# A change to a kernel

A Trainium2 kernel in raw Bass. Each change is traced through the code before it is run; then its result is given, and at the end why.

## The inputs

From the reference program:

~~~python
D_MODEL = 1024
BATCH = 1
SEQ = 256
DEPTH = 1
DEC_BATCH = 8
DEC_SEQ = 8
PAST_LEN = 2048
PAGE_SIZE = 128
D_CONV = D_MODEL // 2
CONV_WIDTH = 31
DN_HEADS = 4
DN_HEAD_DIM = 128
DN_WIDTH = DN_HEADS * DN_HEAD_DIM
SHORT_WIDTH = 4
DELTA_CHUNK = 64
N_EXPERTS = 32
TOP_K = 4
D_FF = D_MODEL
SWIGLU_LIMIT = 7.0
SWIGLU_ALPHA = 1.702
MOE_BLOCK = 128
EPS = 1e-6
D_IN = 2 * D_CONV + 4 * DN_WIDTH + 2 * DN_HEADS + 2 * D_MODEL
kernel_name = "hybrid_conformer_conv_gated_deltanet_moe_step"
_drawn_inputs = setup_inputs
def setup_inputs(seed: int = 0) -> dict:
    key = jax.random.key(seed)
    ks = jax.random.split(key, 32)
    f32 = jnp.float32
    def nrm(k, shape, scale):
        return jax.random.normal(k, shape, f32) * scale
    dt = jnp.exp(jax.random.uniform(ks[12], (DEPTH, DN_HEADS), f32)
                 * (np.log(0.1) - np.log(0.001)) + np.log(0.001))
    dt_bias = dt + jnp.log(-jnp.expm1(-dt))
    return {
        'x_prompt': nrm(ks[0], (BATCH, SEQ, D_MODEL), 1.0),
        'x_sample': nrm(ks[1], (DEC_BATCH, DEC_SEQ, D_MODEL), 1.0),
        'state_conv': nrm(ks[2], (DEPTH, DEC_BATCH, CONV_WIDTH - 1, D_CONV), 0.5),
        'state_short_conv': nrm(ks[3], (DEPTH, DEC_BATCH, SHORT_WIDTH - 1, 3 * DN_WIDTH), 1.0),
        'state_delta': nrm(ks[4], (DEPTH, DEC_BATCH, DN_HEADS, DN_HEAD_DIM, DN_HEAD_DIM), 0.05),
        'norm1_g': 1.0 + nrm(ks[5], (DEPTH, D_MODEL), 0.02),
        'w_in': nrm(ks[6], (DEPTH, D_MODEL, D_IN), D_MODEL ** -0.5),
        'conv_dw_w': nrm(ks[7], (DEPTH, CONV_WIDTH, D_CONV), CONV_WIDTH ** -0.5),
        'conv_dw_b': nrm(ks[8], (DEPTH, D_CONV), 0.02),
        'conv_ln_g': 1.0 + nrm(ks[9], (DEPTH, D_CONV), 0.02),
        'conv_ln_b': nrm(ks[10], (DEPTH, D_CONV), 0.02),
        'w_conv_out': nrm(ks[11], (DEPTH, D_CONV, D_MODEL), D_CONV ** -0.5),
        'short_conv_w': nrm(ks[13], (DEPTH, SHORT_WIDTH, 3 * DN_WIDTH), SHORT_WIDTH ** -0.5),
        'a_log': jnp.log(jax.random.uniform(ks[14], (DEPTH, DN_HEADS), f32, 1.0, 16.0)),
        'dt_bias': dt_bias,
        'delta_norm_g': 1.0 + nrm(ks[15], (DEPTH, DN_HEAD_DIM), 0.02),
        'w_delta_out': nrm(ks[16], (DEPTH, DN_WIDTH, D_MODEL), DN_WIDTH ** -0.5),
        'w_merge_out': nrm(ks[17], (DEPTH, D_MODEL, D_MODEL), D_MODEL ** -0.5),
        'norm2_g': 1.0 + nrm(ks[18], (DEPTH, D_MODEL), 0.02),
        'router_w': nrm(ks[19], (DEPTH, D_MODEL, N_EXPERTS), D_MODEL ** -0.5),
        'router_b': nrm(ks[20], (DEPTH, N_EXPERTS), 0.01),
        'w_gate_up': nrm(ks[21], (DEPTH, N_EXPERTS, D_MODEL, 2 * D_FF), D_MODEL ** -0.5),
        'b_gate_up': nrm(ks[22], (DEPTH, N_EXPERTS, 2 * D_FF), 0.01),
        'w_down': nrm(ks[23], (DEPTH, N_EXPERTS, D_FF, D_MODEL), D_FF ** -0.5),
        'b_down': nrm(ks[24], (DEPTH, N_EXPERTS, D_MODEL), 0.01),
        'final_norm_g': 1.0 + nrm(ks[25], (D_MODEL,), 0.02),
    }
def setup_inputs(seed=0):
    import zlib
    import numpy as np
    out = dict(_drawn_inputs(seed))
    spreads = {}
    factors = {'b_gate_up': 8.0, 'b_down': 8.0, 'final_norm_g': 2.796}
    for name, (base, spread) in spreads.items():
        noise = np.random.default_rng([zlib.crc32(name.encode()), seed]).standard_normal(out[name].shape)
        drawn = base * np.exp(spread * noise) if base else spread * noise
        out[name] = __import__('jax').numpy.asarray(drawn.astype(out[name].dtype))
    for name, factor in factors.items():
        out[name] = (out[name] * factor).astype(out[name].dtype)
    return out
~~~

## The kernel

This version passes the check below. Parts that the changes do not touch are left out, as marked.

~~~python
from contextlib import ExitStack
import numpy as np
import concourse.bass as bass
from concourse import mybir
ALU = mybir.AluOpType
ACT = mybir.ActivationFunctionType
F32 = mybir.dt.float32
I32 = mybir.dt.int32
U32 = mybir.dt.uint32
P = 128
D = 1024
KD = D // P
NP, NSEQ, TS = 256, 8, 8
NS = NSEQ * TS
N = NP + NS
TILES = [(0, 128), (128, 128), (256, 64)]
NT = len(TILES)
# ... lines 18 to 20 left out
H = 4
E = 32
SLOTS = 64
LATE = 32
LATER = (N - SLOTS) // LATE
EPS = 1e-6
# ... lines 27 to 32 stand in the diff
CEXT, SEXT = CPW + NSEQ * CSW, SPW + NSEQ * SSW
LEVELS = 7
SAMPLE_LEVELS = 3
Q_SCALE = P ** -0.5
BIAS_BANKS = [(6, 7), (4, 5)]
# ... lines 38 to 71 left out
class Steps:
    def __init__(self, sem, base=0):
        self.sem, self.base, self.n = sem, base, 0
    def done(self, instruction):
        instruction.then_inc(self.sem, 1)
        self.n += 1
    def wait(self, engine):
        engine.wait_ge(self.sem, self.base + self.n)
def hybrid_step(nc, xT, x_prompt, x_sample, w_main, w_ab, params, consts, conv_state, short_state,
# ... lines 81 to 83 left out
    with ExitStack() as ctx:
        made = {}
        def sem(name):
            if name not in made:
                made[name] = ctx.enter_context(nc.semaphore(name))
            return made[name]
        SIZE = 53200
        arena = ctx.enter_context(nc.sbuf_tensor("arena", [P, SIZE], F32))
        ps = ctx.enter_context(nc.psum_tensor("ps", [P, 8, 512], F32))
        def region(at, *shape):
            n = int(np.prod(shape))
            assert at + n <= SIZE, (at, shape)
            v = arena[:, at:at + n]
            if len(shape) == 1:
                return v
            names = "abcd"[:len(shape)]
            return v.rearrange(f"p ({' '.join(names)}) -> p {' '.join(names)}",
                               **{m: s for m, s in zip(names[1:], shape[1:])})
# ... lines 102 to 109 left out
        xs = take(NT, D)
        con_at = at[0]
        ident = take(P)
# ... lines 113 to 115 left out
        stat, stat_y, stat_t = take(NT), take(NT), take(NT)
# ... lines 117 to 130 left out
        gates = take(NT, E + 1)
# ... lines 132 to 136 left out
        def rows(t):
            return slice(0, P) if t < 2 else slice(P - NS, P)
# ... lines 139 to 143 left out
        hT = region(6656, KD, N)
# ... lines 145 to 169 left out
        s_decay = early(H, NSEQ)
        sm = early(NT, 8)
        ekl = early(NT, H)
# ... lines 173 to 211 stand in the diff
        def prm(name):
            o, w = PAR[name]
            return par[:, o:o + w]
        ones, cid = cst("ones"), cst("ident")
        levels = cst("levels").rearrange("p (l n) -> p l n", l=LEVELS)
        qT, kT, vT = qkv[:, 0:H], qkv[:, H:2 * H], qkv[:, 2 * H:3 * H]
# ... lines 218 to 223 left out
        def heads(b, rows, n):
            return ps[0:rows, b, :].rearrange("p (h n) -> p h n", h=H)[:, :, 0:n]
        def over(a, rows, *shape):
            return a.to_broadcast([rows, *shape])
        def tok(t):
            return slice(TILES[t][0], TILES[t][0] + TILES[t][1])
        block = ctx.enter_context(nc.Block())
        @block.sync
        def _(sp):
            sp.dma_start(x_fm, xT).then_inc(sem("ld_xT"), 16)
# ... lines 234 to 260 stand in the diff
                    sp.dma_start(gu[p][:, 2 * r:2 * r + 2], w_gate_up[bass.ds(e, 1), 2 * r * P:2 * (r + 1) * P, :]
                                 .rearrange("o (k p) n -> p (o k) n", p=P)).then_inc(sem(f"ld_gu{p}_{r}"), 16)
# ... lines 263 to 267 left out
            sp.wait_ge(sem("s_s_done"), H)
            sp.dma_start(bg, b_gate_up).then_inc(sem("ld_bg"), 16)
            for name, value in FRONT_STORES:
                sp.wait_ge(sem(name), value)
            load_gu(0, 0)
# ... lines 273 to 278 stand in the diff
            def released(e):
                sp.wait_ge(sem("y_mm"), e + 1)
                later = sp.value_load(flags[0:1, bass.ds(e * LATER, 1)], min_val=0, max_val=1)
                with sp.If(later):
                    with sp.Fori(0, LATER) as b:
                        f = sp.value_load(flags[0:1, bass.ds(e * LATER + b, 1)], min_val=0, max_val=1)
                        with sp.If(f):
                            sp.reg_add(blocks, blocks, 1)
                    sp.wait_ge(sem("late_y_mm"), sp.snap(blocks))
                    sp.sem_inc(sem("late_released"), 1)
            with sp.Fori(0, E // 2 - 1) as i:
                for p in range(2):
                    released(2 * i + p)
                    load_dn(2 * i + (p + 1))
# ... lines 293 to 300 stand in the diff
            pool.memset(cext[:, :, 0:CW - 1], 0.0).then_inc(sem("zeros"), 1)
# ... lines 302 to 306 left out
            pool.dma_start(xs[:, 0:2], x_prompt.rearrange("(t p) n -> p t n", p=P)).then_inc(sem("ld_x"), 16)
            pool.dma_start(xs[0:NS, 2], x_sample).then_inc(sem("ld_x"), 16)
            pool.dma_start(wco, w_conv_out.rearrange("(k p) n -> p k n", p=P)).then_inc(sem("ld_wco"), 16)
            pool.wait_ge(sem("glu"), 2 * CC)
            pool.wait_ge(sem("ld_hist"), 16 * (CC + NSEQ))
# ... lines 312 to 314 left out
            pool.wait_ge(sem("u_evac"), Z0)
# ... lines 316 to 329 stand in the diff
        def _(act):
            def root(y, v, count):
                act.wait_ge(sem("root_in"), count)
                act.activation(y, v, ACT.Sqrt).then_inc(sem("root_out"), 1)
            act.dma_start(par, params).then_inc(sem("ld_par"), 16)
            act.dma_start(con, consts).then_inc(sem("ld_con"), 16)
            act.dma_start(ident, consts[:, CON["ident"][0]:CON["ident"][0] + P]).then_inc(sem("ld_con"), 16)
# ... lines 337 to 340 left out
            root(rb_y, rb, 1)
# ... lines 342 to 348 stand in the diff
                    act.activation(csq[:, c - VAL0], src, ACT.Copy).then_inc(sem("u_evac"), 1)
                elif c < Z0:
                    act.activation(qext[:, c - Q0, SW - 1:SPW], src[:, 0:NP], ACT.Copy)
                    act.activation(qext_s[:, c - Q0, :, SW - 1:], seqs(src), ACT.Copy).then_inc(sem("u_evac"), 1)
                elif c < GA0:
                    act.activation(zs[:, c - Z0], src, ACT.Silu).then_inc(sem("u_evac"), 1)
                elif c < GB0:
                    act.activation(sgA[:, c - GA0], src, ACT.Sigmoid).then_inc(sem("u_evac"), 1)
                else:
                    act.activation(sgB[:, c - GB0], src, ACT.Sigmoid).then_inc(sem("u_evac"), 1)
            for c in range(MEAN_AT + 1):
                evacuate(c)
            act.wait_ge(sem("c_centred"), 1)
            act.activation(csq, cacc, ACT.Square).then_inc(sem("c_squared"), 1)
# ... lines 363 to 374 stand in the diff
            act.activation(x_fm, qkv[:, 0:2 * H], ACT.Square).then_inc(sem("qkv_act"), 1)
            act.wait_ge(sem("ld_par"), 16)
            act.activation(prm("a_log"), prm("a_log"), ACT.Exp).then_inc(sem("decay_act"), 1)
            root(head_y, head_ss, 3)
            act.wait_ge(sem("sp_in"), 1)
            act.activation(t2, t2, ACT.Exp, scale=-1.0).then_inc(sem("decay_act"), 1)
# ... lines 381 to 388 stand in the diff
                if t == 0:
                    act.wait_ge(sem("co_done"), 1)
                act.activation(eg[:, :, tok(t)], heads(0, P, n), ACT.Exp).then_inc(sem("eg_ready"), 1)
                act.wait_ge(sem("d_pre"), t + 1)
                act.activation(dT[0:n, :, tok(t)], dT[0:n, :, tok(t)], ACT.Exp).then_inc(sem("d_exp"), 1)
                act.wait_ge(sem("ekl_pre"), t + 1)
                act.activation(ekl[0:n, t], ekl[0:n, t], ACT.Exp).then_inc(sem("ekl_ready"), 1)
                act.wait_ge(sem("at_mm"), t + 1)
                act.activation(vb[0:n, t], heads(6, n, P), ACT.Copy).then_inc(sem("vb_ready"), 1)
            for t in range(NT):
                n = TILES[t][1]
                act.wait_ge(sem(f"inv_umm{t}"), 1)
                act.activation(tI[0:n, t, :, 0:n], heads(2 * t, n, n), ACT.Copy).then_inc(sem(f"inv_u{t}"), 1)
            for l in range(1, LEVELS):
                for t in range(NT):
                    if t == 2 and l >= SAMPLE_LEVELS:
                        continue
                    n = TILES[t][1]
                    act.wait_ge(sem(f"inv_umm{t}"), l + 1)
# ... lines 408 to 413 stand in the diff
            act.activation(oT[:, :, P:2 * P], heads(7, P, P), ACT.Copy).then_inc(sem("o_copied"), 1)
            act.wait_ge(sem("x_mm"), 1)
            act.wait_ge(sem("w2_read"), 1)
            xv = ps[:, 2, :].rearrange("p (h s a t) -> p h s a t", h=H, s=NSEQ, a=2)
# ... lines 418 to 421 left out
            act.activation(osq, oT, ACT.Square).then_inc(sem("o_squared"), 1)
            root(head_y, head_ss, 4)
            def square_x(t):
                n = TILES[t][1]
                act.wait_ge(sem("x2_done"), 2 * t + 2)
                if t:
                    act.wait_ge(sem("x2_ss"), t)
                act.activation(junk[0:n], xs[0:n, t], ACT.Square,
                               accum_out=stat[0:n, t:t + 1]).then_inc(sem("x2_ss"), 1)
                root(stat_y[0:n, t:t + 1], stat[0:n, t:t + 1], 5 + t)
            def exp_top(t):
                r = rows(t)
                act.wait_ge(sem("top_ready"), t + 1)
                act.activation(top[r, t, 0:4], top[r, t, 0:4], ACT.Exp,
                               bias=rsm[r, t:t + 1], accum_out=rsm[r, 4 + t:5 + t]).then_inc(sem("top_exp"), 1)
# ... lines 437 to 439 left out
            square_x(2)
# ... lines 441 to 449 stand in the diff
            act.activation(xt, ps[:, 3, :], ACT.Copy).then_inc(sem("xt_ready"), 1)
            act.wait_ge(sem("routed"), 1)
            with act.Fori(0, E // 2) as i:
                for p in range(2):
# ... lines 454 to 458 left out
                    act.activation(xt, ps[:, 3, :], ACT.Copy).then_inc(sem("xt_ready"), 1)
                    act.wait_ge(sem("t_mm"), e + 1)
                    act.activation(actT, heads(0, P, P), ACT.Copy).then_inc(sem("gt_ready"), 1)
                    if p:
                        act.activation(gT, ps[:, 1, 0:N], ACT.Copy).then_inc(sem("gt_ready"), 1)
                    act.wait_ge(sem("y_mm"), e + 1)
                    act.activation(ysb[SLOTS * p:SLOTS * (p + 1), 0], ps[0:SLOTS, 2, :], ACT.Copy)
                    act.activation(ysb[SLOTS * p:SLOTS * (p + 1), 1], ps[SLOTS:P, 2, :],
                                   ACT.Copy).then_inc(sem("y_ready"), 1)
                    later = act.value_load(flags[0:1, bass.ds(e * LATER, 1)], min_val=0, max_val=1)
                    with act.If(later):
                        with act.Fori(0, LATER) as b:
                            f = act.value_load(flags[0:1, bass.ds(e * LATER + b, 1)], min_val=0, max_val=1)
                            with act.If(f):
                                m = act.snap(blocks)
                                act.wait_ge(sem("late_x_gathered"), m + 1)
                                act.activation(xt[0:2 * LATE], ps[0:2 * LATE, 3, :],
                                               ACT.Copy).then_inc(sem("late_xt_ready"), 1)
# ... lines 477 to 480 left out
                                act.activation(actT[:, :, 0:2 * LATE], heads(1, P, 2 * LATE), ACT.Copy)
                                act.activation(late_g, ps[0:2 * LATE, 4, 0:N], ACT.Copy).then_inc(sem("late_gt_ready"), 1)
# ... lines 483 to 494 stand in the diff
                for t in range(NT):
                    for h in range(count):
                        c = 2 * H * t + h
                        i = pe.matmul(ps[0:TILES[t][1], bank, c:c + 1], squares[:, h, tok(t)], ones[:, 0:1],
# ... lines 499 to 512 left out
            def project(j, first=False):
                for k in range(KD):
                    if first:
                        pe.wait_ge(sem("h_ready"), k + 1)
                    i = pe.matmul(ps[:, j, 0:N], wring[:, j, k], hT[:, k], start=(k == 0), stop=(k == KD - 1))
                i.then_inc(sem("u_mm"), 1)
            def project_ring(c):
                for j in range(RING):
                    pe.wait_ge(sem(f"ld_w{j}"), 16 * (c // RING) + 16)
                    pe.wait_ge(sem("u_evac"), c + (j - RING + 1))
                    project(j)
            for j in range(RING):
                pe.wait_ge(sem(f"ld_w{j}"), 16)
                project(j, first=(j == 0))
            with pe.Fori(1, MEAN_AT // RING) as i:
                for j in range(RING):
                    pe.wait_ge(sem(f"ld_w{j}"), 16 * i + 16)
                    pe.wait_ge(sem("u_evac"), RING * i + (j - RING + 1))
# ... lines 531 to 544 left out
            for m in range(KD):
                if m < 4:
                    pe.wait_ge(sem("u_evac"), MEAN_AT + RING + m + 1)
                else:
                    pe.wait_ge(sem("co_evac"), m - 3)
# ... lines 550 to 556 left out
            for t in range(NT):
                n = TILES[t][1]
                for k in range(KD):
# ... lines 560 to 571 stand in the diff
            pe.wait_ge(sem("qk_norm"), 2)
            pe.wait_ge(sem("g_ready"), 1)
            pe.wait_ge(sem("decay_act"), 4)
            pe.wait_ge(sem("co_evac"), KD)
            for t in range(NT):
                n = TILES[t][1]
# ... lines 578 to 605 stand in the diff
                    n = TILES[t][1]
# ... lines 607 to 614 left out
                for t in range(NT):
# ... lines 616 to 619 left out
                    for h in range(H):
                        i = pe.matmul(heads(2 * t + 1, n, n)[:, h], u_sb[0:n, t, h, 0:n], tT[0:n, t, h, 0:n],
                                      start=True, stop=True)
                    for h in range(H):
# ... lines 624 to 629 stand in the diff
                i = pe.matmul(heads(6, P, P)[:, h], tT[:, 0, h], vb[:, 0, h], start=True, stop=True)
# ... lines 631 to 678 left out
            head_squares(H, osq, 0, sem("on_mm"))
            pe.wait_ge(sem("head_root"), 2)
            spread_heads(0, H, sem("on_mm"))
            pe.wait_ge(sem("og_ready"), 1)
            pe.wait_ge(sem("ld_wdo"), 16)
# ... lines 684 to 689 left out
                i.then_inc(sem("do_mm"), 1)
# ... lines 691 to 704 left out
                    pe.wait_ge(sem("s_s_done"), h)
# ... lines 706 to 722 left out
            pe.wait_ge(sem("ld_wm"), 32)
# ... lines 724 to 733 left out
            pe.wait_ge(sem("x2_done"), 2)
# ... lines 735 to 738 left out
            pe.wait_ge(sem("x2_done"), 4)
            route(1)
            turn_h2(2)
# ... lines 742 to 774 stand in the diff
                    for c in range(2):
                        m = pe.matmul(ps[slots * c:slots * (c + 1), 3, :], pk[rows(t), t, 0:slots],
# ... lines 777 to 814 left out
            pe.wait_ge(sem("ld_bg"), 16)
# ... lines 816 to 822 stand in the diff
                    e = 2 * i + p
# ... lines 824 to 828 left out
                    if p == 0:
                        pe.wait_ge(sem("y_ready"), e + 1)
                        combine(0, *pair, sem("c_mm"))
                        combine(1, *pair, sem("c_mm"))
# ... lines 833 to 841 left out
                    if p == 0:
                        pe.wait_ge(sem("added"), 6 * i + 2)
                        combine(2, *pair, sem("c_mm"))
# ... lines 845 to 869 left out
            pe.wait_ge(sem("y_ready"), E + 1)
            combine(0, *pair, sem("c_mm"))
            combine(1, *pair, sem("c_mm"))
            pe.wait_ge(sem("added"), 3 * E + 2)
            combine(2, *pair, sem("c_mm"))
        @block.vector
        def _(dve):
# ... lines 877 to 880 left out
            tt, ts, stt, cp = dve.tensor_tensor, dve.tensor_scalar, dve.scalar_tensor_tensor, dve.tensor_copy
            def root(y, v, temp, count):
                dve.wait_ge(sem("root_out"), count)
                link(dve.reciprocal(y, y))
                link(tt(temp, y, y, ALU.mult))
                link(stt(out=temp, in0=temp, scalar=-0.5, in1=v, op0=ALU.mult, op1=ALU.mult))
                link(stt(out=y, in0=temp, scalar=1.5, in1=y, op0=ALU.add, op1=ALU.mult))
            def head_sums(n, bank, scale):
                for r, t in ((P, slice(0, 2)), (NS, slice(2, 3))):
                    src = ps[0:r, bank, 2 * H * t.start:2 * H * t.stop].rearrange("p (t n) -> p t n", n=2 * H)
# ... lines 891 to 893 left out
                i.then_inc(sem("root_in"), 1)
# ... lines 895 to 900 left out
            ts(rb, ps[:, 4, 0:N], 1.0 / D, EPS, ALU.mult, ALU.add).then_inc(sem("root_in"), 1)
# ... lines 902 to 908 left out
                dve.wait_ge(sem("u_evac"), VAL0 + j + 1)
# ... lines 910 to 939 left out
            dve.wait_ge(sem("u_evac"), Z0)
# ... lines 941 to 949 left out
            ts(rb, ps[:, 5, 0:N], 1.0 / (CC * P), EPS, ALU.mult, ALU.add).then_inc(sem("root_in"), 1)
# ... lines 951 to 956 left out
                tt(mixed[:, m], ps[:, m % 4, 0:N], sgA[:, m], ALU.mult).then_inc(sem("co_evac"), 1)
# ... lines 958 to 966 left out
            stt(out=t2, in0=t1, scalar=-1.0, in1=t1, op0=ALU.mult, op1=ALU.max).then_inc(sem("sp_in"), 1)
            dve.wait_ge(sem("decay_act"), 2)
            ts(t2, t2, 1.0, None, ALU.add).then_inc(sem("sp_in"), 1)
# ... lines 970 to 979 left out
            dve.memset(stat, 0.0).then_inc(sem("co_done"), 1)
            for t in range(NT):
                n = TILES[t][1]
                dve.wait_ge(sem("prep_mm"), t + 1)
                tt(kbT[:, :, tok(t)], heads(1, P, n), kT[:, :, tok(t)], ALU.mult).then_inc(sem("kb1"), 1)
                step.done(cp(sm[0:n, t], ps[0:n, 2, 0:8]))
                tt(vbT[:, :, tok(t)], heads(1, P, n), vT[:, :, tok(t)], ALU.mult).then_inc(sem("kb_ready"), 1)
                step.wait(dve)
                dve.wait_ge(sem("eg_ready"), t + 1)
                for h in range(H):
                    i = ts(dT[0:n, h, tok(t)], heads(0, n, n)[:, h], sm[0:n, t, h:h + 1], 0.0,
                           ALU.subtract, ALU.min)
                    if h < H - 1:
# ... lines 993 to 1006 stand in the diff
            step.wait(dve)
            for t in range(NT):
                n = TILES[t][1]
                link(tt(mT[0:n, t, :, 0:n], aT[0:n, :, tok(t)], over(levels[0:n, 0, 0:n].unsqueeze(1), n, H, n), ALU.mult))
# ... lines 1011 to 1030 left out
            cp(vnew[:, 0], heads(6, P, P)).then_inc(sem("v_ready"), 1)
            dve.wait_ge(sem("s_mm"), 1)
            cp(s_p, heads(0, P, P)).then_inc(sem("s_p_done"), 1)
# ... lines 1034 to 1062 left out
            dve.wait_ge(sem("on_mm"), 1)
# ... lines 1064 to 1068 left out
            dve.wait_ge(sem("on_mm"), 2)
            tt(oT, oT, ps[:, 0:H, 0:N], ALU.mult).then_inc(sem("og_ready"), 1)
            for m in range(KD):
                dve.wait_ge(sem("do_mm"), m + 1)
# ... lines 1073 to 1089 left out
                i.then_inc(sem("s_s_done"), 1)
            def residual(t, c, src):
                part = xs[0:TILES[t][1], t, c * 512:(c + 1) * 512]
                tt(part, part, src, ALU.add).then_inc(sem("x2_done"), 1)
            def norm(t):
                n, col = TILES[t][1], slice(t, t + 1)
                dve.wait_ge(sem("x2_ss"), t + 1)
                ts(stat[0:n, col], stat[0:n, col], 1.0 / D, EPS, ALU.mult, ALU.add).then_inc(sem("root_in"), 1)
# ... lines 1098 to 1118 left out
                cp(topf[r, t], topi[r, t]).then_inc(sem("top_ready"), 1)
            def weights(t):
                r = rows(t)
                dve.wait_ge(sem("top_ready"), t + 1)
# ... lines 1123 to 1133 left out
                        i.then_inc(sem("gates_ready"), 1)
                        dve.wait_ge(sem("gates_ready"), t + 1)
# ... lines 1136 to 1167 left out
            weights(1)
            largest(2)
# ... lines 1170 to 1180 stand in the diff
                step.done(stt(out=pos[r, t, 0:E], in0=ps[r, 1, t * E:(t + 1) * E], scalar=1.0, in1=mask[r, t],
                              op0=ALU.add, op1=ALU.mult))
            step.wait(dve)
# ... lines 1184 to 1186 left out
            step.wait(dve)
# ... lines 1188 to 1196 left out
            def select(e, p):
                cp(sel[p], over(ident_on[:, bass.ds(e * 4, 4)].unsqueeze(2), P, 4, SLOTS)).then_inc(sem("sel_ready"), 1)
            def move_x(out, slots, mm, ready, i):
                dve.wait_ge(mm, i)
                src = ps[:, 3, 0:8 * slots].rearrange("p (j c s) -> p j c s", j=4, c=2)
# ... lines 1202 to 1205 left out
            def clamp(n, gate, mm, clamped, i):
                dve.wait_ge(mm, i + 1)
                ts(tmp[0:n], gate, LIMIT, None, ALU.min).then_inc(clamped, 1)
            def swiglu(n, upper, sig, ready, chain, i):
# ... lines 1210 to 1212 left out
                ts(actb[0:n], upper, -LIMIT, LIMIT, ALU.max, ALU.min).then_inc(chain, 1)
                dve.wait_ge(chain, 2 * i + 2)
                stt(out=actb[0:n], in0=actb[0:n], scalar=1.0, in1=tmp[0:n], op0=ALU.add, op1=ALU.mult).then_inc(ready, 1)
            def add(t, mm, done, i):
                n = TILES[t][1]
                dve.wait_ge(mm, NT * i + (t + 1))
                for c in range(2):
                    part = xs[0:n, t, c * 512:(c + 1) * 512]
                    tt(part, part, ps[0:n, COMBINE_BANKS[t][c], :], ALU.add).then_inc(done, 1)
            first = lambda r: iota[r, 0:SLOTS]
            place(0, first, SLOTS, sem("p_ready"))
            select(0, 0)
# ... lines 1225 to 1241 stand in the diff
                    dve.wait_ge(sem("x_gathered"), e + 1)
                    place(e + 1, first, SLOTS, sem("p_ready"))
# ... lines 1244 to 1247 left out
                    if p == 0:
                        add(0, sem("c_mm"), sem("added"), i)
                    move_x(xg[1 - p], SLOTS, sem("xg_mm"), sem("xg_ready"), e + 2)
                    if p == 0:
                        add(1, sem("c_mm"), sem("added"), i)
                        add(2, sem("c_mm"), sem("added"), i)
                    later = dve.value_load(flags[0:1, bass.ds(e * LATER, 1)], min_val=0, max_val=1)
                    with dve.If(later):
                        with dve.Fori(0, LATER) as b:
                            f = dve.value_load(flags[0:1, bass.ds(e * LATER + b, 1)], min_val=0, max_val=1)
                            with dve.If(f):
# ... lines 1259 to 1263 left out
                                weigh(e, lambda t: pk[rows(t), t, LATE:2 * LATE], its)
                                clamp(2 * LATE, ps[0:2 * LATE, 0, :], sem("late_h_mm"), sem("late_clamped"), m)
                                swiglu(2 * LATE, ps[2 * LATE:4 * LATE, 0, :], sem("late_sig"),
                                       sem("late_act_ready"), sem("late_swiglu_step"), m)
# ... lines 1268 to 1284 stand in the diff
       ("state_delta", (NSEQ, H, P, P)), ("w_conv_out", (CC * P, D)), ("w_delta_out", (H * P, D)),
       ("w_merge_out", (D, D)), ("router_w", (D, E)), ("w_gate_up", (E, D, 2 * D)),
       ("b_gate_up", (P, 4 * P)), ("w_down", (E, D, D)), ("b_down", (E, D)), ("final_g", (D,))]
OUTS = [("y_prompt", (NP, D)), ("y_sample", (NS, D)), ("conv_p", (P, CC, CW - 1)),
# ... lines 1289 to 1317 left out
def kernel(**inputs):
# ... lines 1319 to 1333 left out
    def rows(a, lead):
        a = a.reshape(P, a.shape[1], lead, a.shape[-1])
        return np.ascontiguousarray(a.transpose(2, 3, 1, 0).reshape(1, lead, a.shape[-1], -1))
# ... lines 1337 to 1339 left out
~~~

## The check

Each version is built for the chip and then run in the instruction-level simulator with its race detector on. The run must end, and the outputs must be finite and agree with the reference within bounds. A version can fail by a data race, a semaphore race, a deadlock, NaN or inf, wrong values, a read of memory that it has not written, or a refusal by the build. The simulator fills memory that was never written with NaN and refuses most reads of bytes that still belong to an earlier tile.

## Change 1, to the kernel above

~~~diff
--- before.py
+++ after.py
@@ -27,6 +27,7 @@
 LIMIT, ALPHA = 7.0, 1.702
 GATE0, VAL0, Q0, K0, V0, Z0, GA0, GB0, NCH = 0, 4, 8, 12, 16, 20, 24, 32, 40
 RING = 4
+LAST_PARTS = [0, 6, 12, 17, 22, 27, 32]
 MEAN_AT = NCH - 3 * RING
 CPW, CSW = CW - 1 + NP, CW - 1 + TS
 SPW, SSW = SW - 1 + NP, SW - 1 + TS
@@ -173,39 +174,40 @@
         assert f[0] <= base, f[0]
         wco = s0.rearrange("p a b -> p (a b)").rearrange("p (k n) -> p k n", k=CC)
         wdo = region(15416, H, D)
+        wlast = region(15416, RING, KD, P)
         dT = region(0, H, N)
         kbT = region(1280, H, N)
         kq = region(2560, 2, H, N)
         vbT = region(5120, H, N)
-        eg = region(6400, H, N)
-        aT = region(7680, H, N)
-        scT = region(8960, H, N)
-        tI = region(10240, NT, H, P)
-        tT = region(11776, NT, H, P)
-        u_sb = region(13312, NT, H, P)
+        eg = region(9216, H, N)
+        aT = region(10496, H, N)
+        scT = region(11776, H, N)
+        tI = region(0, NT, H, P)
+        tT = region(13056, NT, H, P)
         vb, mT, kg, w_sb, vnew = (region(late_at + n * NT * H * P, NT, H, P) for n in range(5))
         w2T = region(late_at + NT * H * P, H, NS)
-        s_p = region(14848, H, P)
-        oT = region(1280, H, N)
-        osq = region(7680, H, N)
-        vm = region(10240, NSEQ, P)
-        wm = [region(2560 + k * D, D) for k in range(5)] + [region(11776 + k * D, D) for k in range(3)]
+        u_sb = vnew
+        s_p = region(14592, H, P)
+        oT = region(10496, H, N)
+        osq = region(0, H, N)
+        vm = region(8704, NSEQ, P)
+        wm = [region(2560 + k * D, D) for k in range(6)] + [region(11776 + k * D, D) for k in range(2)]
         h2T = region(0, KD, N)
         rw = region(14848, KD, E)
         late_ones, late_before = region(15104, P), region(15232, P)
         late_later, late_bias = region(15360, LATER), region(15368, E)
-        bdn = region(7680, D)
-        gmT = region(8960, N)
-        logit = region(9280, NT, E)
-        top = region(9376, NT, 8)
-        topi = region(9400, NT, 8).bitcast(U32)
-        topf = region(9424, NT, 8)
-        hot = region(9448, E)
-        rsm = region(9480, 64)
-        mask = region(9544, NT, E)
+        bdn = region(10496, D)
+        gmT = region(9728, N)
+        logit = region(10048, NT, E)
+        top = region(10144, NT, 8)
+        topi = region(10168, NT, 8).bitcast(U32)
+        topf = region(10192, NT, 8)
+        hot = region(10216, E)
+        rsm = region(10248, 64)
+        mask = region(10312, NT, E)
         junk = region(late_at + 3 * NT * H * P, D)
-        fg = region(0, D)
-        yout = region(2048, NT, D)
+        fg = region(KD * 2 * D, D)
+        yout = region(KD * 2 * D + D, NT, D)
         def cst(name, rows=P):
             o, w = CON[name]
             return con[0:rows, o:o + w]
@@ -234,27 +236,31 @@
             sp.dma_start(wab, w_ab).then_inc(sem("ld_ab"), 16)
             for j in range(RING):
                 sp.dma_start(wring[:, j], w_main[j]).then_inc(sem(f"ld_w{j}"), 16)
-            with sp.Fori(1, NCH // RING) as i:
+            with sp.Fori(1, NCH // RING - 1) as i:
                 for j in range(RING):
                     sp.wait_ge(sem("u_mm"), i * RING + (j - RING + 1))
                     sp.dma_start(wring[:, j], w_main[bass.ds(i * RING + j, 1)].rearrange(
                         "o p k n -> (o p) k n")).then_inc(sem(f"ld_w{j}"), 16)
             sp.wait_ge(sem("short_done"), 1)
             sp.wait_ge(sem("qext_out"), 16 * (1 + NSEQ))
-            sp.dma_start(wdo, w_delta_out.rearrange("(k p) n -> p k n", p=P)).then_inc(sem("ld_wdo"), 16)
+            for j in range(RING):
+                sp.wait_ge(sem("u_mm"), NCH - 2 * RING + j + 1)
+                sp.dma_start(wlast[:, j], w_main[NCH - RING + j]).then_inc(sem(f"ld_w{j}"), 16)
             sp.wait_ge(sem("co_mm"), KD)
             sp.dma_start(s0, state_delta.rearrange("s h k v -> k (s h) v")).then_inc(sem("ld_s0"), 16)
+            sp.wait_ge(sem("u_mm"), NCH)
+            sp.dma_start(wdo, w_delta_out.rearrange("(k p) n -> p k n", p=P)).then_inc(sem("ld_wdo"), 16)
             sp.wait_ge(sem("o_done"), 1)
             sp.wait_ge(sem("s_p_out"), 16)
             w_merge = w_merge_out.rearrange("(k p) n -> p k n", p=P)
-            sp.dma_start(region(2560, 5, D), w_merge[:, 0:5]).then_inc(sem("ld_wm"), 16)
-            sp.dma_start(region(11776, 3, D), w_merge[:, 5:8]).then_inc(sem("ld_wm"), 16)
+            sp.dma_start(region(2560, 6, D), w_merge[:, 0:6]).then_inc(sem("ld_wm"), 16)
+            sp.dma_start(region(11776, 2, D), w_merge[:, 6:8]).then_inc(sem("ld_wm"), 16)
             sp.dma_start(rw, router_w.rearrange("(k p) n -> p k n", p=P)).then_inc(sem("ld_rw"), 16)
             for out, name in ((late_ones, "ones"), (late_before, "before"), (late_later, "later")):
                 o, w = CON[name]
                 sp.dma_start(out, consts[:, o:o + w]).then_inc(sem("ld_rw"), 16)
             sp.dma_start(late_bias, params[:, PAR["router_b"][0]:PAR["router_b"][0] + E]).then_inc(sem("ld_rw"), 16)
-            sp.wait_ge(sem("on_mm"), 1)
+            sp.wait_ge(sem("do_mm"), KD)
             sp.dma_start(bdn[0:E], b_down).then_inc(sem("ld_rw"), 16)
             def load_gu(e, p):
                 for r in range(KD // 2):
@@ -273,6 +279,7 @@
             sp.wait_ge(sem("m_mm"), 2 * NT - 1)
             load_dn(0)
             sp.wait_ge(sem("routed"), 1)
+            sp.wait_ge(sem("bd_mm"), 2 * NT)
             load_gu(1, 1)
             blocks = sp.alloc_register("sp_blocks")
             sp.reg_mov(blocks, 0)
@@ -293,8 +300,12 @@
                     load_gu(2 * i + (p + 2), p)
             released(E - 2)
             load_dn(E - 1)
-            released(E - 1)
             sp.dma_start(fg, final_g.rearrange("(o n) -> o n", o=1).to_broadcast([P, D])).then_inc(sem("ld_bg"), 16)
+            for t in range(NT):
+                sp.wait_ge(sem("y_out"), t + 1)
+                out = y_prompt[t * P:(t + 1) * P] if t < 2 else y_sample
+                sp.dma_start(out, yout[0:TILES[t][1], t]).then_inc(sem("y_stored"), 16)
+            sp.wait_ge(sem("y_stored"), 16 * NT)
         @block.gpsimd
         def _(pool):
             pool.memset(unit, 1.0).then_inc(sem("zeros"), 1)
@@ -316,14 +327,17 @@
             pool.dma_start(short_p, qext[:, :, SPW - (SW - 1):SPW]).then_inc(sem("qext_out"), 16)
             for s in range(NSEQ):
                 pool.dma_start(short_s[:, :, s], qext_s[:, :, s, TS:]).then_inc(sem("qext_out"), 16)
+            for t in range(NT):
+                pool.wait_ge(sem("eg_ready"), t + 1)
+                pool.wait_ge(sem("kb1"), t + 1)
+                pool.tensor_tensor(kq[:, 0, :, tok(t)], kbT[:, :, tok(t)], eg[:, :, tok(t)],
+                                   ALU.mult).then_inc(sem("kq_ready"), 1)
+                pool.tensor_tensor(kq[:, 1, :, tok(t)], qT[:, :, tok(t)], eg[:, :, tok(t)],
+                                   ALU.mult).then_inc(sem("kq_ready"), 1)
             pool.wait_ge(sem("s_p_done"), 2)
             pool.dma_start(delta_p.rearrange("h k v -> k h v"), s_p).then_inc(sem("s_p_out"), 16)
             pool.wait_ge(sem("s_s_done"), H)
             pool.dma_start(delta_s.rearrange("s h k v -> k (s h) v"), s0).then_inc(sem("s_s_out"), 16)
-            pool.wait_ge(sem("y_out"), NT)
-            pool.dma_start(y_prompt.rearrange("(t p) n -> p t n", p=P), yout[:, 0:2]).then_inc(sem("y_stored"), 16)
-            pool.dma_start(y_sample, yout[0:NS, 2]).then_inc(sem("y_stored"), 16)
-            pool.wait_ge(sem("y_stored"), 32)
             for name, value in FRONT_STORES:
                 pool.wait_ge(sem(name), value)
         @block.scalar
@@ -342,7 +356,7 @@
             act.wait_ge(sem("x_norm_mm"), 1)
             def evacuate(c):
                 act.wait_ge(sem("u_mm"), c + 1)
-                src = ps[:, c % 4, 0:N]
+                src = ps[:, c % 4 if c < NCH - RING else 6 + c % 2, 0:N]
                 if c < VAL0:
                     act.activation(sg[:, c], src, ACT.Sigmoid).then_inc(sem("u_evac"), 1)
                 elif c < Q0:
@@ -363,12 +377,14 @@
             for c in range(MEAN_AT + 1, MEAN_AT + RING):
                 evacuate(c)
             root(rb_y, rb, 2)
-            for c in range(MEAN_AT + RING, MEAN_AT + 2 * RING):
+            for c in range(MEAN_AT + RING, MEAN_AT + RING + 2):
                 evacuate(c)
             act.wait_ge(sem("c_normed"), 1)
             for j in range(CC):
                 act.activation(cacc[:, j], cacc[:, j], ACT.Silu, scale=prm("ln_g")[:, j:j + 1],
                                bias=prm("ln_b")[:, j:j + 1]).then_inc(sem("c_act"), 1)
+            for c in range(MEAN_AT + RING + 2, MEAN_AT + 2 * RING):
+                evacuate(c)
             act.wait_ge(sem("short_done"), 1)
             act.activation(qkv, qkv, ACT.Silu).then_inc(sem("qkv_act"), 1)
             act.wait_ge(sem("qkv_act"), 1)
@@ -381,8 +397,6 @@
             act.wait_ge(sem("sp_in"), 2)
             act.activation(t2, t2, ACT.Ln).then_inc(sem("decay_act"), 1)
             act.activation(beta, ab[:, :, H:2 * H], ACT.Sigmoid).then_inc(sem("decay_act"), 1)
-            for c in range(MEAN_AT + 2 * RING, NCH):
-                evacuate(c)
             for t in range(NT):
                 n = TILES[t][1]
                 act.wait_ge(sem("prep_mm"), t + 1)
@@ -408,6 +422,8 @@
                     if l > 1:
                         act.wait_ge(sem(f"inv_tmm{t}"), l - 1)
                     act.activation(u_sb[0:n, t, :, 0:n], heads(2 * t, n, n), ACT.Copy).then_inc(sem(f"inv_u{t}"), 1)
+                for c in range(LAST_PARTS[l - 1] // KD, LAST_PARTS[l] // KD):
+                    evacuate(NCH - RING + c)
             act.wait_ge(sem("o_mm"), 1)
             act.activation(oT[:, :, 0:P], heads(7, P, P), ACT.Copy).then_inc(sem("o_copied"), 1)
             act.wait_ge(sem("o_mm"), 2)
@@ -441,9 +457,9 @@
             exp_top(1)
             exp_top(2)
             act.wait_ge(sem("gates_mm"), 1)
-            act.activation(gmT[0:E, 0:NP], ps[0:E, 3, 0:NP], ACT.Copy).then_inc(sem("gmT_ready"), 1)
+            act.activation(gmT[0:E, 0:NP], ps[0:E, 0, 0:NP], ACT.Copy).then_inc(sem("gmT_ready"), 1)
             act.wait_ge(sem("gates_mm"), 2)
-            act.activation(gmT[0:E, NP:N], ps[0:E, 3, NP:N], ACT.Copy).then_inc(sem("gmT_ready"), 1)
+            act.activation(gmT[0:E, NP:N], ps[0:E, 0, NP:N], ACT.Copy).then_inc(sem("gmT_ready"), 1)
             blocks = act.alloc_register("act_blocks")
             act.reg_mov(blocks, 0)
             act.wait_ge(sem("x_gathered"), 1)
@@ -483,12 +499,12 @@
                                 act.wait_ge(sem("late_y_mm"), m + 1)
                                 act.activation(late_y, ps[0:2 * LATE, 2, :], ACT.Copy).then_inc(sem("late_y_ready"), 1)
                                 act.reg_add(blocks, blocks, 1)
-            act.wait_ge(sem("all_added"), 1)
             for t in range(NT):
                 n = TILES[t][1]
+                act.wait_ge(sem("added"), 3 * E + 2 * (t + 1))
                 act.activation(yout[0:n, t], xs[0:n, t], ACT.Square,
                                accum_out=stat[0:n, t:t + 1]).then_inc(sem("x2_ss"), 1)
-            root(stat_y, stat, 8)
+                root(stat_y[0:n, t:t + 1], stat[0:n, t:t + 1], 8 + t)
         @block.tensor
         def _(pe):
             def head_squares(count, squares, bank, done):
@@ -560,12 +576,7 @@
                     i = pe.matmul(ps[0:n, 5, 8 * t:8 * t + 8], hT[:, k, tok(t)], wab[:, k],
                                   start=(k == 0), stop=(k == KD - 1))
             i.then_inc(sem("ab_mm"), 1)
-            for j in range(RING):
-                pe.wait_ge(sem(f"ld_w{j}"), 16 * (NCH // RING))
-                pe.wait_ge(sem("co_evac"), KD - RING + j + 1)
-                project(j)
             pe.wait_ge(sem("head_root"), 1)
-            pe.wait_ge(sem("u_evac"), NCH)
             pe.wait_ge(sem("g_ready"), 1)
             spread_heads(0, H, sem("qk_mm"))
             spread_heads(H, 2 * H, sem("qk_mm"))
@@ -578,28 +589,43 @@
                 incl = cst("incl") if t < 2 else cst("incl_s", NS)
                 same = ones if t < 2 else cst("same_s", NS)
                 if t:
-                    pe.wait_ge(sem("prep_read"), t)
-                    pe.wait_ge(sem("vb_ready"), t)
+                    pe.wait_ge(sem("d_pre"), t)
+                    pe.wait_ge(sem("eg_ready"), t)
                 for h in range(H):
                     pe.matmul(heads(0, P, n)[:, h], over(gd[0:n, t, h:h + 1], n, P), incl, start=True, stop=True)
                     pe.matmul(heads(1, P, n)[:, h], over(beta[0:n, t, h:h + 1], n, P), cid[0:n, 0:n],
                               start=True, stop=True)
-                    pe.transpose(heads(5, n, P)[:, h], kT[:, h, tok(t)], cid)
+                    pe.transpose(heads((5, 7, 5)[t], n, P)[:, h], kT[:, h, tok(t)], cid)
                 pe.matmul(ps[0:n, 2, 0:H], incl, gd[0:n, t], start=True, stop=True)
                 pe.matmul(ps[0:n, 2, H:2 * H], same, gd[0:n, t], start=True, stop=True).then_inc(sem("prep_mm"), 1)
                 pe.wait_ge(sem("kb_ready"), t + 1)
+                if t:
+                    pe.wait_ge(sem("prep_read"), t)
+                    pe.wait_ge(sem("vb_ready"), t)
                 for h in range(H):
                     pe.matmul(heads(3, n, n)[:, h], kT[:, h, tok(t)], kbT[:, h, tok(t)], start=True, stop=True)
                     pe.matmul(heads(4, n, n)[:, h], kT[:, h, tok(t)], qT[:, h, tok(t)], start=True, stop=True)
                     i = pe.transpose(heads(6, n, P)[:, h], vbT[:, h, tok(t)], cid)
                 i.then_inc(sem("at_mm"), 1)
+            def project_last(first, end):
+                for m in range(first, end):
+                    j, k = m // KD, m % KD
+                    if k == 0:
+                        pe.wait_ge(sem(f"ld_w{j}"), 16 * (NCH // RING))
+                        if j >= 2:
+                            pe.wait_ge(sem("u_evac"), NCH - RING + j - 1)
+                    i = pe.matmul(ps[:, 6 + j % 2, 0:N], wlast[:, j, k], hT[:, k], start=(k == 0), stop=(k == KD - 1))
+                    if k == KD - 1:
+                        i.then_inc(sem("u_mm"), 1)
             for t in range(NT):
                 n = TILES[t][1]
                 pe.wait_ge(sem("inv_init"), t + 1)
                 for h in range(H):
                     i = pe.transpose(heads(2 * t, n, n)[:, h], tT[0:n, t, h, 0:n], cid[0:n, 0:n])
                 i.then_inc(sem(f"inv_umm{t}"), 1)
+            pe.wait_ge(sem("vb_ready"), NT)
             for l in range(1, LEVELS):
+                project_last(LAST_PARTS[l - 1], LAST_PARTS[l])
                 for t in range(NT):
                     if t == 2 and l >= SAMPLE_LEVELS:
                         continue
@@ -624,6 +650,8 @@
                         i = pe.matmul(heads(2 * t, n, n)[:, h], tT[0:n, t, h, 0:n], u_sb[0:n, t, h, 0:n],
                                       start=True, stop=True)
                     i.then_inc(sem(f"inv_tmm{t}"), 1)
+            pe.wait_ge(sem("kq_ready"), 2 * NT)
+            pe.wait_ge(sem("u_evac"), NCH)
             pe.wait_ge(sem("inv_t0"), LEVELS - 1)
             pe.wait_ge(sem("vb_ready"), NT)
             for h in range(H):
@@ -742,33 +770,31 @@
             pe.wait_ge(sem("top_ready"), 1)
             route(2)
             def turn_gates(t):
-                return pe.transpose(ps[0:E, 3, tok(t)], gates[rows(t), t, 0:E], ident[rows(t), rows(t)])
+                return pe.transpose(ps[0:E, 0, tok(t)], gates[rows(t), t, 0:E], ident[rows(t), rows(t)])
             def bias(t, c, out):
                 pe.matmul(out, gmT[0:E, tok(t)], bdn[0:E, c * 512:(c + 1) * 512],
                           start=True, stop=True).then_inc(sem("bd_mm"), 1)
+            pe.wait_ge(sem("x2_done"), 6)
             pe.wait_ge(sem("gates_ready"), 2)
             turn_gates(0)
             turn_gates(1).then_inc(sem("gates_mm"), 1)
-            pe.wait_ge(sem("gmT_ready"), 1)
-            pe.wait_ge(sem("s_s_done"), H)
-            for t in range(2):
-                for c in range(2):
-                    bias(t, c, ps[:, BIAS_BANKS[t][c], :])
-            pe.wait_ge(sem("gates_ready"), NT)
-            for t in range(NT):
-                n = TILES[t][1]
+            pe.wait_ge(sem("top_ready"), NT)
+            def earlier(t):
                 for u in range(t):
-                    pe.matmul(ps[rows(t), 1, t * E:(t + 1) * E], late_ones[:, 0:n], mask[:, u], start=(u == 0), stop=False)
+                    pe.matmul(ps[rows(t), 1, t * E:(t + 1) * E], late_ones[:, 0:TILES[t][1]], mask[:, u],
+                              start=(u == 0), stop=False)
                 pe.matmul(ps[rows(t), 1, t * E:(t + 1) * E], late_before[rows(t), rows(t)], mask[rows(t), t],
                           start=(t == 0), stop=True)
+            earlier(0)
+            earlier(1)
+            pe.wait_ge(sem("gates_ready"), NT)
+            earlier(2)
             for t in range(NT):
                 i = pe.matmul(ps[:, 1, NT * E:(NT + 1) * E], late_ones[rows(t)], mask[rows(t), t],
                               start=(t == 0), stop=(t == NT - 1))
             i.then_inc(sem("slots_mm"), 1)
+            pe.wait_ge(sem("gmT_ready"), 1)
             turn_gates(2).then_inc(sem("gates_mm"), 1)
-            pe.wait_ge(sem("gmT_ready"), 2)
-            for c in range(2):
-                bias(2, c, ps[NS * c:NS * (c + 1), 0, :])
             def gather(slots, ready, done, i):
                 pe.wait_ge(ready, i)
                 for t in range(NT):
@@ -816,7 +842,13 @@
             blocks = pe.alloc_register("pe_blocks")
             pe.reg_mov(blocks, 0)
             gather(SLOTS, sem("p_ready"), sem("x_gathered"), 1)
+            for t in range(2):
+                for c in range(2):
+                    bias(t, c, ps[:, BIAS_BANKS[t][c], :])
             turn_x(SLOTS, sem("xt_ready"), sem("xg_mm"), 1)
+            pe.wait_ge(sem("gmT_ready"), 2)
+            for c in range(2):
+                bias(2, c, ps[NS * c:NS * (c + 1), 2, :])
             pe.wait_ge(sem("routed"), 1)
             with pe.Fori(0, E // 2) as i:
                 for p in range(2):
@@ -993,14 +1025,11 @@
                         step.done(i)
                 i.then_inc(sem("d_pre"), 1)
                 tt(ekl[0:n, t], sm[0:n, t, H:2 * H], sm[0:n, t, 0:H], ALU.subtract).then_inc(sem("ekl_pre"), 1)
-                dve.wait_ge(sem("kb1"), t + 1)
-                step.done(tt(kq[:, 0, :, tok(t)], kbT[:, :, tok(t)], eg[:, :, tok(t)], ALU.mult))
-                step.done(tt(kq[:, 1, :, tok(t)], qT[:, :, tok(t)], eg[:, :, tok(t)], ALU.mult))
                 dve.wait_ge(sem("d_exp"), t + 1)
                 incl = cst("incl") if t < 2 else cst("incl_s", NS)
                 link(tt(dT[0:n, :, tok(t)], dT[0:n, :, tok(t)], over(incl.unsqueeze(1), n, H, n), ALU.mult))
                 dve.wait_ge(sem("ekl_ready"), t + 1)
-                step.done(tt(kg[0:n, t], heads(5, n, P), over(ekl[0:n, t].unsqueeze(2), n, H, P), ALU.mult))
+                step.done(tt(kg[0:n, t], heads((5, 7, 5)[t], n, P), over(ekl[0:n, t].unsqueeze(2), n, H, P), ALU.mult))
                 dve.wait_ge(sem("at_mm"), t + 1)
                 step.done(tt(aT[0:n, :, tok(t)], heads(3, n, n), dT[0:n, :, tok(t)], ALU.mult))
                 tt(scT[0:n, :, tok(t)], heads(4, n, n), dT[0:n, :, tok(t)], ALU.mult).then_inc(sem("prep_read"), 1)
@@ -1170,11 +1199,6 @@
             weights(2)
             step.done(dve.memset(gT, 0.0))
             step.done(dve.memset(ysb, 0.0))
-            for t in range(2):
-                for c in range(2):
-                    dve.wait_ge(sem("bd_mm"), 2 * t + c + 1)
-                    part = xs[:, t, c * 512:(c + 1) * 512]
-                    step.done(tt(part, part, ps[:, BIAS_BANKS[t][c], :], ALU.add))
             dve.wait_ge(sem("slots_mm"), 1)
             for t in range(NT):
                 r = rows(t)
@@ -1225,17 +1249,19 @@
             fl3 = flags[0:1].rearrange("p (e b) -> p e b", b=LATER)
             link(tt(fl3, over(ps[0:1, 1, NT * E:(NT + 1) * E].unsqueeze(2), 1, E, LATER),
                     over(late_later[0:1].unsqueeze(1), 1, E, LATER), ALU.is_gt))
-            for c in range(2):
-                dve.wait_ge(sem("bd_mm"), 5 + c)
-                part = xs[0:NS, 2, c * 512:(c + 1) * 512]
-                step.done(tt(part, part, ps[NS * c:NS * (c + 1), 0, :], ALU.add))
-            step.wait(dve)
-            dve.memset(stat_y, 0.0).then_inc(sem("y_ready"), 1)
             dve.memset(stat, 0.0).then_inc(sem("routed"), 1)
             dve.wait_ge(sem("routed"), 1)
             blocks = dve.alloc_register("dve_blocks")
             dve.reg_mov(blocks, 0)
             move_x(xg[0], SLOTS, sem("xg_mm"), sem("xg_ready"), 1)
+            for t in range(NT):
+                for c in range(2):
+                    dve.wait_ge(sem("bd_mm"), 2 * t + c + 1)
+                    part = xs[0:TILES[t][1], t, c * 512:(c + 1) * 512]
+                    step.done(tt(part, part, ps[:, BIAS_BANKS[t][c], :] if t < 2 else ps[NS * c:NS * (c + 1), 2, :],
+                                 ALU.add))
+            step.wait(dve)
+            dve.memset(stat_y, 0.0).then_inc(sem("y_ready"), 1)
             with dve.Fori(0, E // 2) as i:
                 for p in range(2):
                     e = 2 * i + p
@@ -1268,17 +1294,20 @@
                                 for t in range(NT):
                                     add(t, sem("late_c_mm"), sem("late_added"), m)
                                 dve.reg_add(blocks, blocks, 1)
-            for t in range(NT):
-                add(t, sem("c_mm"), sem("added"), E // 2)
-            dve.memset(stat, 0.0).then_inc(sem("all_added"), 1)
+            def final_norm(t):
+                n, col = TILES[t][1], slice(t, t + 1)
+                dve.wait_ge(sem("x2_ss"), NT + t + 1)
+                ts(stat[0:n, col], stat[0:n, col], 1.0 / D, EPS, ALU.mult, ALU.add).then_inc(sem("root_in"), 1)
+                root(stat_y[0:n, col], stat[0:n, col], stat_t[0:n, col], 8 + t)
+                stt(out=yout[0:n, t], in0=xs[0:n, t], scalar=stat_y[0:n, col], in1=fg[0:n],
+                    op0=ALU.mult, op1=ALU.mult).then_inc(sem("y_out"), 1)
+            add(0, sem("c_mm"), sem("added"), E // 2)
+            add(1, sem("c_mm"), sem("added"), E // 2)
             dve.wait_ge(sem("ld_bg"), 32)
-            dve.wait_ge(sem("x2_ss"), 2 * NT)
-            ts(stat, stat, 1.0 / D, EPS, ALU.mult, ALU.add).then_inc(sem("root_in"), 1)
-            root(stat_y, stat, stat_t, 8)
-            for t in range(NT):
-                n = TILES[t][1]
-                stt(out=yout[0:n, t], in0=xs[0:n, t], scalar=stat_y[0:n, t:t + 1], in1=fg[0:n],
-                    op0=ALU.mult, op1=ALU.mult).then_inc(sem("y_out"), 1)
+            final_norm(0)
+            add(2, sem("c_mm"), sem("added"), E // 2)
+            final_norm(1)
+            final_norm(2)
 INS = [("xT", (P, KD, N)), ("x_prompt", (NP, D)), ("x_sample", (NS, D)),
        ("w_main", (NCH, P, KD, P)), ("w_ab", (P, KD, 8)), ("params", (P, NPAR)), ("consts", (P, NCON)),
        ("conv_state", (P, CC, NSEQ, CW - 1)), ("short_state", (P, QC, NSEQ, SW - 1)),
~~~

### Trace

1. Hunks in order.
 - Constants: `LAST_PARTS = [0, 6, 12, 17, 22, 27, 32]`.
 - Layout: `wlast` shares 15416 with `wdo`; `eg`, `aT`, `scT`, `tI`, `tT`, `u_sb`, `s_p`, `oT`, `osq`, `vm`, `wm`, `bdn`, the router buffers, `fg` and `yout` move.
 - SP: the ring loop stops one trip earlier; `wlast` loads; `wdo` is later; `bdn` waits for `do_mm`; `load_gu(1, 1)` waits for `bd_mm`; `released(E - 1)` goes; the y stores come here.
 - Pool: computes `kq`, incrementing `kq_ready`; loses the y stores.
 - ACT: chunks 36..39 come from banks 6 and 7 inside the inversion; 34 and 35 follow the conv Silu; `gmT` comes from bank 0; the final squares and roots go per tile.
 - PE: prep waits split, bank 7 for tile 1, `project_last`, `kq_ready` wait, routing reorder, bias matmuls later.
 - DVE: `kq` products go, bias adds move, final norm per tile.

2. Last ring loads. `NCH // RING - 1` is 9, so trips are 1..8. `ld_w{j}` reaches 16 + 128 = 144, then 160 from `wlast`. `project_last` waits for `16 * (NCH // RING)` = 160. SP first waits `u_mm` 33 + j, so PE's wait for 144 on that semaphore is already past. `wdo` overwrites `wlast` only after `u_mm` reaches 40. Closed.

3. Can `project_last` deadlock with ACT? Integer division of `LAST_PARTS` by 8 gives 0,0,1,2,2,3,4, so ACT evacuates chunk 36 at the end of l=2, 37 at l=3, none at l=4, 38 at l=5, 39 at l=6. PE starts j=2 at m=16, in l=3, waiting for `u_evac` 37; ACT's l=2 needs only PE work of l=2. PE starts j=3 at m=24, in l=5, waiting for 38, met at l=3. Each chunk's last matmul is issued before its ACT evacuation. Banks agree: `6 + j % 2` and `6 + c % 2`. No cycle.

4. Are banks 6 and 7 free then? Bank 6 holds the `vbT` transposes, and `pe.wait_ge(sem("vb_ready"), NT)` stands before the loop. Bank 7 holds tile 1's k transposes, read by DVE for `kg` before `inv_init`, which PE waited for. Bank 5 at t=2 is covered by `prep_read` 1, waited in trip t=1, after tile 0's `kg` read.

5. Prep banks 0 to 2. The next tile's PE writes wait for `d_pre` and `eg_ready`, covering both readers of bank 0; `kb_ready`, waited in the previous trip, covers bank 1, and bank 2's copy to `sm` precedes the `d_pre` increment. Closed by those waits.

6. ACT reorder. `co_mm` for m=0..3 waits for `u_evac` 33..36. Chunks 34 and 35 evacuate after `c_normed` and the Silu; neither printed wait depends on `co_mm`. No cycle appears.

7. Layout at prep time. `hT` is 6656..9216 and must now live through the inversion. `kbT` 1280..2560, `kq` 2560..5120, `vbT` 5120..6400, `eg` 9216..10496, `aT` to 11776, `scT` to 13056, `tT` to 14592 avoid it. `tI = region(0, NT, H, P)` occupies 0..1536, so it covers all of `dT` (0..1280) and the first 256 words of `kbT`. Who still reads those when ACT writes `tI`?

8. `dT`: its last reader is DVE's `scT` product. `inv_init` comes later on the in-order DVE queue through linked work on `aT`, so those reads come before the matching ACT write.

9. `kbT`: PE reads it before `at_mm`, ahead of its own inversion transposes. The other reader is new: `pool.tensor_tensor(kq[:, 0, :, tok(t)], kbT[:, :, tok(t)], eg[:, :, tok(t)], ALU.mult)`.
 - Head 0 is 1280..1600: tile 0 reads 1280..1408, tile 1 reads 1408..1536.
 - ACT's `tI[0:n, t, :, 0:n]` for t=2 begins at 1024 with steps of 128 per head. Head 2 is 1280..1344, head 3 is 1408..1472, on partitions 0..63.
 - Both are inside the words Pool reads, for tiles 0 and 1.

10. Does anything order the Pool reads before the ACT write? ACT waits `inv_umm2` >= 1, from PE; PE waits `inv_init` 3, from DVE. Pool signals through `kq_ready`, and the only printed wait is `pe.wait_ge(sem("kq_ready"), 2 * NT)`, after the whole level loop, much later than the `tI` copies. The diff removes DVE's own two `kq` products, which `step.done` counted and `step.wait(dve)` joined before the inversion; no Pool wait takes their place. Pool's later increments concern `s_p_out` and the stores. Some DVE inversion lines are not printed, but `kq_ready` first appears in the added lines of this diff.

11. Could the earlier semaphores order it the other way? `eg_ready` and `kb1` make Pool wait for ACT and DVE; they say nothing of Pool's end. The Trainium skill's architecture page says that the engines run in parallel and synchronise only through semaphores. Pool may therefore still read `kbT` while ACT writes `tI`, and a late Pool would put wrong values in `kq`. The pair is unordered.

12. `u_sb = vnew`: `vnew[:, 0]` is written from bank 6 results that PE issues after its last `u_sb` read for that tile. `osq` at 0 and `oT` on `aT` come after `o_mm`. Closed.

13. Routing. `turn_gates(2)` into bank 0 waits `gmT_ready` 1, so ACT's read is over. Bias matmuls give `bd_mm` 1..6 in DVE's order 2t+c+1. Bank 2's first y result must follow DVE's activation work, itself queued after the bias adds.

14. Tail. Sixteen pairs add 6 each: `added` is 96 = 3E, then 98, 100, 102, matching `3 * E + 2 * (t + 1)`. `root_in` is 8, 9, 10. `final_norm(0)` needs only tile 0's two adds, and PE's combine(2) needs 98, already given. `ld_bg` is 32 after `fg`. The `gu` declarations are left out, so the exact bytes of `fg` against expert 31 cannot be formed; loading after `released(E - 2)` is consistent with p=0's buffer. Three y stores make 48.

15. Forecast. Counts and queue order hold elsewhere. The fault met first is Pool's read of `kbT` head 0 against ACT's write of `tI` tile 2, at 1280..1344 and 1408..1472, with no semaphore path between them. Ordinary timing may keep them apart, but a race detector judging order should report it; a data race is expected.

Verdict before the run: it fails with a data race (chance of passing: 20 in 100).

### Result

The version failed with a data race.

~~~text
RaceCondition: Single-core race (core 0)
WRITE(arena) without proper synchronization with prior op READ(arena) which is Pool instruction #38, but this WRITE is only synchronized with Pool instructions through #7.
Prior Instruction I-428 :  PL TensorTensor wait:S[kb1]>=1 out=[dt.float32@arena_set+2560:[[53200, 128], [320, 4], [1, 128]]] in=[dt.float32@arena_set+1280:[[53200, 128], [320, 4], [1, 128]], dt.float32@arena_set+9216:[[53200, 128], [320, 4], [1, 128]]] op=AluOpType.mult  update:S[kq_ready]++1
Current Instruction I-600 : ACT Activation wait:S[inv_umm2]>=1 out=[dt.float32@arena_set+1024:[[53200, 64], [128, 4], [1, 64]]] in=[dt.float32@ps_set+2048:[[4096, 64], [128, 4], [1, 64]], 0, 1, 0] func=ActivationFunctionType.Copy  update:S[inv_u2]++1
~~~

## Trying a fix

Steps 9 and 10 found it. Pool instruction #38 (I-428) reads tile 0 of `kbT` at 1280; ACT's I-600 writes `tI` tile 2 from 1024 after only `inv_umm2`. That write is synchronised with Pool through #7, so ACT needs a wait on `kq_ready`.

~~~diff
--- before.py
+++ after.py
@@ -410,4 +410,5 @@
                 act.wait_ge(sem("at_mm"), t + 1)
                 act.activation(vb[0:n, t], heads(6, n, P), ACT.Copy).then_inc(sem("vb_ready"), 1)
+            act.wait_ge(sem("kq_ready"), 2 * NT)
             for t in range(NT):
                 n = TILES[t][1]
~~~

Pool increments `kq_ready` twice per tile, so a count of 6 orders all its `kbT` reads before any ACT write to `tI`. Pool needs only `eg_ready` and `kb1`, both given during preparation, so the wait adds no cycle. The main risk is a second race that this one hid, in the moved late regions or in bank use whose lines are left out. Chance of passing: 80 in 100.

The patched version passed the check.

The run confirms that six counts of `kq_ready` before the first `tI` copy cure the fault; the patched version was not run on a chip. The order is somewhat wider than needed: only tile 2's copy overlaps `kbT`, and only in the words that Pool's products of tiles 0 and 1 read. PE could hold the wait instead, before its inversion transposes. "Pool needs only `eg_ready` and `kb1`" leaves out earlier waits in Pool's queue, such as `u_evac` at `Z0`.

## Why change 1 failed

The rule is the architecture page's: engines run in parallel and synchronise only through semaphores. Before the change DVE made the `kq` products itself, and `step.wait(dve)` joined them before the inversion; `tI` also lay at 10240, clear of `kbT`. A chip has the same hazard and would get wrong `kq` values if Pool ran late (not run).

The trace in hindsight. The forecast before the run was right. Steps 9 and 10 decided it: the head 2 overlap, and the lone `kq_ready` wait "after the whole level loop".

Steps 10, 12 and 14 touched lines left out: parts of the DVE inversion, the PE lines after the loop, and the `gu` regions. The message settles the doubt of step 10, since it finds no order between the two accesses. The patched version settles the others for the check: it keeps the change's layout and adds one wait.

To carry over. When work moves to another engine, or a buffer is laid over one of its inputs, follow the semaphore path from each reader's completion to the first write that overlaps what it reads. A wait that serves only the consumer of the result may come too late.
